# A change to a kernel

A Trainium2 kernel in Tile. Each change is traced through the code before it is run; then its result is given, and at the end why.

## The inputs

From the reference program:

~~~python
D_MODEL = 1024
BATCH = 1
SEQ = 512
DEPTH = 2
M_HEADS = 4
M_DQK = 64
M_DV = 128
M_CHUNK = 64
M_CONV = 4
M_QK_W = M_HEADS * M_DQK
M_V_W = M_HEADS * M_DV
A_HEADS = 8
A_KV_HEADS = 2
A_HEAD_DIM = 64
A_GROUP = A_HEADS // A_KV_HEADS
A_Q_W = A_HEADS * A_HEAD_DIM
A_KV_W = A_KV_HEADS * A_HEAD_DIM
WINDOW = 128
N_BUCKETS = 32
MAX_DISTANCE = 128
N_EXPERTS = 16
N_GROUPS = 4
EXPERTS_PER_GROUP = N_EXPERTS // N_GROUPS
GROUP_SCORE_TOPK = 2
TOP_K = 2
D_EXPERT = 512
IN_SIZES = (M_QK_W, M_QK_W, M_V_W, M_V_W, M_HEADS, M_HEADS,
            A_Q_W, A_KV_W, A_KV_W, D_MODEL, D_MODEL)
D_IN = M_QK_W * 2 + M_V_W * 2 + M_HEADS * 2 + A_Q_W + A_KV_W * 2 + D_MODEL * 2
EPS = 1e-6
NEG_INF = -1e30
kernel_name = 'hybrid_mlstm_swa_groupmoe_block'
_drawn_inputs = setup_inputs
def setup_inputs(seed: int = 0) -> dict:
    key = jax.random.key(seed)
    ks = jax.random.split(key, 23)
    def nrm(k, shape, scale):
        return jax.random.normal(k, shape, jnp.float32) * scale
    return {
        'x': nrm(ks[0], (BATCH, SEQ, D_MODEL), 1.0),
        'c': nrm(ks[1], (BATCH, D_MODEL), 1.0),
        'w_ada': nrm(ks[2], (DEPTH, D_MODEL, 6 * D_MODEL), 0.5 * D_MODEL ** -0.5),
        'b_ada': nrm(ks[3], (DEPTH, 6 * D_MODEL), 0.02),
        'w_norm1': 1.0 + nrm(ks[4], (DEPTH, D_MODEL), 0.02),
        'w_in': nrm(ks[5], (DEPTH, D_MODEL, D_IN), D_MODEL ** -0.5),
        'conv_w': nrm(ks[6], (DEPTH, M_CONV, 2 * M_QK_W), M_CONV ** -0.5),
        'conv_b': nrm(ks[7], (DEPTH, 2 * M_QK_W), 0.02),
        'b_igate': nrm(ks[8], (DEPTH, M_HEADS), 0.1),
        'b_fgate': jnp.linspace(3.0, 6.0, M_HEADS, dtype=jnp.float32)[None, :]
                   + nrm(ks[9], (DEPTH, M_HEADS), 0.1),
        'w_mnorm': 1.0 + nrm(ks[10], (DEPTH, M_V_W), 0.02),
        'sinks': nrm(ks[11], (DEPTH, A_HEADS), 0.5),
        'rel_bias': nrm(ks[12], (N_BUCKETS, A_HEADS), 0.3),
        'w_br_m': nrm(ks[13], (DEPTH, M_V_W, D_MODEL), M_V_W ** -0.5),
        'w_br_a': nrm(ks[14], (DEPTH, A_Q_W, D_MODEL), A_Q_W ** -0.5),
        'w_out': nrm(ks[15], (DEPTH, D_MODEL, D_MODEL), D_MODEL ** -0.5),
        'w_norm2': 1.0 + nrm(ks[16], (DEPTH, D_MODEL), 0.02),
        'w_router': nrm(ks[17], (D_MODEL, N_EXPERTS), D_MODEL ** -0.5),
        'router_bias': nrm(ks[18], (N_EXPERTS,), 0.01),
        'w_gate_e': nrm(ks[19], (DEPTH, N_EXPERTS, D_MODEL, D_EXPERT), D_MODEL ** -0.5),
        'w_up_e': nrm(ks[20], (DEPTH, N_EXPERTS, D_MODEL, D_EXPERT), D_MODEL ** -0.5),
        'w_down_e': nrm(ks[21], (DEPTH, N_EXPERTS, D_EXPERT, D_MODEL), D_EXPERT ** -0.5),
        'w_final': 1.0 + nrm(ks[22], (D_MODEL,), 0.02),
    }
def setup_inputs(seed=0):
    import zlib
    import numpy as np
    out = dict(_drawn_inputs(seed))
    spreads = {}
    factors = {'conv_b': 3.706, 'b_igate': 55.64, 'w_mnorm': 4.455, 'sinks': 5.299, 'w_final': 7.983}
    for name, (base, spread) in spreads.items():
        noise = np.random.default_rng([zlib.crc32(name.encode()), seed]).standard_normal(out[name].shape)
        drawn = base * np.exp(spread * noise) if base else spread * noise
        out[name] = __import__('jax').numpy.asarray(drawn.astype(out[name].dtype))
    for name, factor in factors.items():
        out[name] = (out[name] * factor).astype(out[name].dtype)
    return out
~~~

## The kernel

This version passes the check below. Parts that the changes do not touch are left out, as marked.

~~~python
import math
from collections import deque
from contextlib import ExitStack
import concourse.bass as bass
import concourse.tile as tile
from concourse import mybir
from concourse.bass import ds
from concourse._compat import with_exitstack
import concourse._compat as _compat
def _warn_once_fixed(msg, *args, **kwargs):
    pass
_compat.warn_once_per_call_stack = _warn_once_fixed
# ... lines 13 to 23 left out
OP = mybir.AluOpType
# ... lines 25 to 28 left out
D = 1024
S = 512
NL = 2
# ... lines 32 to 58 left out
KB = 8
TB = 4
# ... lines 61 to 67 left out
def tile_trunk(ctx, tc, x, c, w_ada, b_ada, w_norm1, w_in, conv_w, conv_b, b_igate, b_fgate, w_mnorm,
# ... lines 69 to 71 left out
    V, A, G, T, SP = nc.vector, nc.scalar, nc.gpsimd, nc.tensor, nc.sync
    con = ctx.enter_context(tc.tile_pool(name="con", bufs=1))
    dr = ctx.enter_context(tc.tile_pool(name="dr", bufs=1, space=DRAM))
    pp = ctx.enter_context(tc.tile_pool(name="pp", bufs=8, space=PSUM))
    ringp = ctx.enter_context(tc.tile_pool(name="ring", bufs=3))
    wsp = ctx.enter_context(tc.tile_pool(name="wsp", bufs=3))
    sm = ctx.enter_context(tc.tile_pool(name="sm", bufs=2))
    rsm = ctx.enter_context(tc.tile_pool(name="rsm", bufs=1))
    xq = ctx.enter_context(tc.tile_pool(name="xq", bufs=8))
    xf = x.rearrange("o s d -> (o s) d")
    of = out.rearrange("o s d -> (o s) d")
    def ps(name="ps"):
        return pp.tile([128, 512], F32, tag="ps", name=name)
    def raw_chunk(src, a, eng=None):
        t = ringp.tile([128, 2048], F32, tag="raw", name="raw")
# ... lines 87 to 91 left out
    def hl(n):
        wh = wsp.tile([128, 1024], F32R, tag="wh", name="wh")
        wl = wsp.tile([128, 1024], F32R, tag="wl", name="wl")
        return wh.rearrange("p (a b) -> p a b", a=n), wl.rearrange("p (a b) -> p a b", a=n)
    def mm3(o, lh, ll, rh, rl, start, stop):
        T.matmul(o, lh, rh, start=start, stop=False)
        T.matmul(o, lh, rl, start=False, stop=False)
        return T.matmul(o, ll, rh, start=False, stop=stop)
    def queue(*ins):
        for a, b in zip(ins, ins[1:]):
            tc.add_manual_dep(b.ins, a.ins.name, mybir.DependencyInfo(mybir.DependencyClass.NoSync,
                                                                      mybir.DependencyReason.DATA), reason="queue")
    def dump(name, ap):
        if dbg is not None and name in dbg:
# ... lines 106 to 108 left out
    ident = con.tile([128, 128], F32, name="ident")
    V.tensor_scalar(ident, jp, 0.0, None, op0=OP.is_equal)
    ones1 = con.tile([128, 1], F32, name="ones1")
    V.memset(ones1, 1.0)
    NPR = 48 + 16 + 16 + 4
# ... lines 114 to 117 left out
    T.transpose(pt[:, :8], cr, ident[:8, :8])
    cs = con.tile([128, 8], F32, name="cs")
    A.activation(cs, pt[:, :8], AF.Silu)
    xt = {}
    xd = dr.tile([S, D], F32, name="xd")
    def load_x(src, eng):
        for t in range(TB):
            for i in range(2):
                xt[t, i] = xq.tile([128, 512], F32, tag="xq", name="x")
                eng.dma_start(xt[t, i], src[t * 128:(t + 1) * 128, i * 512:(i + 1) * 512])
# ... lines 128 to 134 left out
    def params_turn(l, pr):
        pt = ps("prT")
        T.transpose(pt[:, :NPR], pr[:NPR], ident[:NPR, :NPR])
        pc = con.tile([128, NPR], F32, name=f"pc{l}")
        V.tensor_copy(pc, pt[:, :NPR])
        pcol.append(pc)
    params_turn(0, params_load(0, wsp.tile([128, D], F32, tag="wh", name="pr0")[:, :128], A))
    load_x(xf, SP)
    h2d = [dr.tile([S, D], F32, name=f"h2d{l}") for l in range(NL)]
    y2d = dr.tile([2 * S, D], F32, name="y2d")
    modd = [dr.tile([4, 8, 128], F32, name=f"modd{l}") for l in range(NL)]
    mc = [con.tile([128, 2, 8], F32, name=f"mc{l}") for l in range(NL)]
    wr = con.tile([128, KB, NE], F32, name="wr")
# ... lines 148 to 152 left out
    before = con.tile([128, 128], BF, name="before")
# ... lines 154 to 163 left out
    wr2 = con.tile([128, NL, KB, NE], F32, name="wr2")
# ... lines 165 to 169 left out
        V.tensor_scalar(identb, jp, 0.0, None, op0=OP.is_equal)
        V.tensor_scalar(before, jp, 0.0, None, op0=OP.is_gt)
        V.tensor_scalar(maskbig, jp, 0.0, 1e30, op0=OP.is_lt, op1=OP.mult)
# ... lines 173 to 190 left out
    def bias_load(t5):
# ... lines 192 to 194 left out
        V.tensor_scalar(antid, sumi, 0.0, None, op0=OP.is_equal)
        bscr = dr.tile([8, 384], F32, name="bscr")
        rbt = sm.tile([8, 32], F32, name="rbt", bufs=1)
# ... lines 198 to 217 left out
    def bias_turn(btile, antid, brs):
        for g, brev in enumerate(brs):
            p = ps("brevT")
            T.matmul(p, antid, brev, start=True, stop=True)
            A.copy(btile.rearrange("p h k -> p (h k)")[:, g * 512:(g + 1) * 512], p)
        G.dma_start(btd, btile)
    class Ada:
        def __init__(self, l, part):
            self.l, self.part, self.i = l, part, 0
            self.acc = wsp.tile([128, D], F32, tag=("acc", "m3")[part % 2], name="acc", bufs=1)
        def step(self):
            i = self.i
            ch = raw_chunk(w_ada[self.l, i * 256:(i + 1) * 256, self.part * D:(self.part + 1) * D]
                           .rearrange("(a p) n -> p a n", p=128), 2)
            for a in range(2):
                kb = 2 * i + a
                if kb == 0:
                    V.tensor_scalar(self.acc, ch[:, a], cs[:, 0:1], None, op0=OP.mult)
                else:
                    V.scalar_tensor_tensor(self.acc, ch[:, a], cs[:, kb:kb + 1], self.acc, op0=OP.mult, op1=OP.add)
            self.i += 1
        def split(self):
            t = [tmp5(n)[:, :512].bitcast(BF) for n in ("adah", "adam", "adal")]
            A.copy(t[0], self.acc)
            V.tensor_sub(self.acc, self.acc, t[0])
            A.copy(t[1], self.acc)
            V.tensor_sub(t[2], self.acc, t[1])
            self.addends = t
        def finish(self):
            l, part = self.l, self.part
# ... lines 248 to 251 left out
            pc = pcol[l]
            bcol = pc[:, part * 8:part * 8 + 8]
            if part == 0:
                V.tensor_add(mc[l][:, 1], p[:, :8], bcol)
                return
            t = mc2[:, part - 3] if part in (3, 4) else sm.tile([128, 8], F32, name="adat")
            V.tensor_add(t, p[:, :8], bcol)
            if part == 1:
                V.scalar_tensor_tensor(mc[l][:, 0], t, 1.0, pc[:, 48:56], op0=OP.add, op1=OP.mult)
                return
            if part == 2:
                V.tensor_scalar(t, t, 0.5, None, op0=OP.mult)
            if part == 4:
                V.scalar_tensor_tensor(t, t, 1.0, pc[:, 56:64], op0=OP.add, op1=OP.mult)
            self.t = t
        def turn(self):
            if self.part < 2:
                return
            tb = self.t[:, :, None].to_broadcast([128, KB, NE])
            if self.part == 4:
                V.tensor_mul(wr2[:, self.l], wr, tb)
            if self.part == 3:
                w3 = sm.tile([128, KB, NE], F32, name="w3", bufs=1)
                V.tensor_mul(w3, wr, tb)
                p = ps("bvec")
                for kb in range(KB):
                    T.matmul(p[:, :NE], onesf, w3[:, kb], start=kb == 0, stop=kb == KB - 1)
                V.tensor_copy(bvec[:, self.l], p[:, :NE])
            p2 = ps("adar")
            T.transpose(p2[:8, :128], self.t, ident)
            r = sm.tile([8, 128], F32, name="adarow")
            V.tensor_copy(r, p2[:8, :128])
            G.dma_start(modd[self.l][self.part - 2], r)
# ... lines 285 to 306 left out
    def mod_row(l, i, t):
        G.dma_start(t, bass.AP(tensor=modd[l].tensor, offset=modd[l].offset + i * 1024, ap=[[0, 128], [1, D]]))
    def rsqrt1(o, v, V=V):
        V.tensor_scalar(o.bitcast(I32), v.bitcast(I32), -0.5, 1597463007.0, op0=OP.mult, op1=OP.add)
        q = sm.tile([128, 3], F32, name="nwc")
        V.tensor_scalar(q[:, 2:3], v, -1.0 / 8192, None, op0=OP.mult)
        a, b = q[:, 0:1], q[:, 1:2]
        V.tensor_scalar(a, o, o, v, op0=OP.mult, op1=OP.mult)
        V.tensor_scalar(b, a, -3.0, o, op0=OP.add, op1=OP.mult)
        V.tensor_scalar(a, b, b, v, op0=OP.mult, op1=OP.mult)
# ... lines 317 to 319 left out
    def rsqrt(o, v, n):
        V.tensor_scalar(o.bitcast(I32), v.bitcast(I32), -0.5, 1597463007.0, op0=OP.mult, op1=OP.add)
        q = sm.tile([128, n], F32, name="nwt", tag=f"nwt{n}")
        for _ in range(3):
            V.tensor_mul(q, o, o)
            V.scalar_tensor_tensor(q, q, -0.5, v, op0=OP.mult, op1=OP.mult)
            last = V.scalar_tensor_tensor(o, q, 1.5, o, op0=OP.add, op1=OP.mult)
        return last
    def rstd(r, s0, s1, V=V):
        v = sm.tile([128, 2], F32, name="msq")
        o = V.tensor_scalar(v[:, 0:1], s0, 1.0 / D, EPS, op0=OP.mult, op1=OP.add)
        V.tensor_scalar(v[:, 1:2], s1, 1.0 / D, v[:, 0:1], op0=OP.mult, op1=OP.add)
        return o, rsqrt1(r, v[:, 1:2], V)
    def rms(tt):
        ss = sm.tile([128, 2], F32, name="ss")
        for i in range(2):
            A.activation(ps("junk"), xt[tt, i], AF.Square, accum_out=ss[:, i:i + 1])
        r = sm.tile([128, 1], F32, name="rstd", bufs=4)
        rstd(r, ss[:, 0:1], ss[:, 1:2])
        return r
# ... lines 340 to 347 stand in the diff
    wts = con.tile([128, 2, TB], F32, name="wts")
    late = con.tile([128, 2, TB], F32, name="late")
    early = con.tile([128, 2, TB], F32, name="early")
    firsts = con.tile([128, TB], F32, name="firsts")
    G.iota(firsts, pattern=[[128, TB]], base=0, channel_multiplier=0, allow_small_or_imprecise_dtypes=True)
    wall = con.tile([128, 2, TB], F32, name="wall")
    gidx0 = con.tile([128, 2], I32, name="gidx0")
    pk = con.tile([128, 2, TB], F32, name="pk")
    rr = con.tile([128, TB], F32, name="rr")
    slot = con.tile([128, NE], I32, name="slot")
    gidx = con.tile([128, NE], I32, name="gidx")
    def mixer(l):
        es = ExitStack()
        tpa = tc.alloc_tile_pool(name=f"tpa{l}", bufs=4, side="right")
        tpb = es.enter_context(tc.tile_pool(name=f"tpb{l}", bufs=31))
        mp = es.enter_context(tc.tile_pool(name=f"mp{l}", bufs=2))
        def t512(name, dt=F32, pool=None):
            return (pool or tpb).tile([128, 512 if pool else 516], dt, tag="t", name=name)
        def t5(name, dt=F32, pool=None):
            return t512(name, dt, pool)[:, :512]
# ... lines 368 to 376 left out
        hts = [[tpa.tile([128, 2048], F32R, tag="raw", name=n).rearrange("p (a b) -> p a b", a=4) for n in ("hh", "hl")]
               for _ in range(2)]
        def make_h(kbs):
            qf, qh, ql = [], [], []
            for kb in kbs:
                if kb not in hps:
                    turn_x(kb)
                p = hps.pop(kb)
                hf = t5("hf")
                a_, b_ = mc[l][:, 0, kb:kb + 1], mc[l][:, 1, kb:kb + 1]
                h_, l_ = [v[:, kb % 4] for v in hts[kb // 4]]
# ... lines 388 to 391 left out
                qh.append(A.copy(h_, hf))
                ql.append(V.tensor_sub(l_, hf, h_))
                hh.append(h_)
                hlo.append(l_)
            if kbs[0] == 0:
                queue(qf[0], qf[2], ql[0], *qf[4:5], ql[1], ql[2], *qf[6:7], *ql[3:])
                queue(qf[1], qh[0], qf[3], qh[1], qh[2], *qf[5:6], *qh[3:5], *qf[7:8], *qh[5:])
            else:
                queue(qf[0], ql[0], qf[2], *ql[1:])
                queue(qh[0], qf[1], qh[1], qf[3], *qh[2:])
# ... lines 402 to 406 left out
        def split(views):
            wh, wl = hl(8)
            for (a, b, src) in views:
                A.copy(wh[:, :, a:b], src)
                (G if "first" in st else V).tensor_sub(wl[:, :, a:b], src, wh[:, :, a:b])
            return wh, wl
        def unitT(wh, wl, p=None, kbs=range(KB)):
            p = ps("winT") if p is None else p
            for kb in kbs:
                mm3(p, wh[:, kb, :], wl[:, kb, :], hh[kb], hlo[kb], kb == 0, kb == KB - 1)
# ... lines 417 to 432 left out
        def body_qk(i):
            def f(w):
                p = st.pop(("qk", i)) if ("qk", i) in st else unitT(*w)
                pc = pcol[l]
                y = t5("cv")
                A.activation(y, p, AF.Identity, scale=pc[:, 64 + 12 + i:64 + 13 + i], bias=pc[:, 80 + i:81 + i])
                for j in range(3):
                    s_ = 3 - j
                    V.scalar_tensor_tensor(y[:, s_:], p[:, :512 - s_], pc[:, 64 + 4 * j + i:65 + 4 * j + i], y[:, s_:],
# ... lines 442 to 446 left out
        def prep_gates():
# ... lines 448 to 451 left out
            for (a, s_) in ((0, 0), (32, 4)):
                A.copy(wh[:, :, a:a + 4], g[:, :, s_:s_ + 4])
                V.tensor_sub(wh[:, :, a + 64:a + 68], g[:, :, s_:s_ + 4], wh[:, :, a:a + 4])
            return wh
        def body_gates(w):
            pg = ps("winT")
            for kb in range(KB):
                T.matmul(pg, w[:, kb], hh[kb], start=kb == 0, stop=False)
                T.matmul(pg, w[:, kb], hlo[kb], start=False, stop=kb == KB - 1)
            p = t5("gp")[0:36]
            A.copy(p, pg[64:100])
# ... lines 463 to 476 left out
            for cc in range(4):
                cs_ = slice(cc * 128, (cc + 1) * 128)
# ... lines 479 to 500 left out
        def prep_tok(key, c0, j):
            def f():
# ... lines 503 to 507 left out
                ch = chq[key][:, (j % 2) * 2:(j % 2) * 2 + 2, :]
                wh, wl = hl(2)
                A.copy(wh, ch)
                (G if "first" in st else V).tensor_sub(wl, ch, wh)
                return wh, wl
            return f
        def body_tok(key, j, fin):
            def f(w):
# ... lines 516 to 518 left out
                for t in range(TB):
                    for a in range(2):
                        kb = 2 * j + a
                        tk = slice(t * 128, (t + 1) * 128)
                        mm3(st[key][t], hh[kb][:, tk], hlo[kb][:, tk], wh[:, a], wl[:, a], kb == 0, kb == KB - 1)
# ... lines 524 to 528 left out
        def fin_v(t, p):
            v = t512(f"v{t}")
            v1[t] = v.rearrange("p (h e) -> p h e", h=4)
            A.copy(v1[t][:, :, 0:128], p.rearrange("p (h e) -> p h e", h=4))
# ... lines 533 to 553 left out
                    t = ringp.tile([128, 2048], F32, tag="raw", name="raw")
# ... lines 555 to 568 left out
        def body_kv(i):
            def f(w):
                p = unitT(*w)
                kvT[i] = t5(f"kv{i}")
                A.copy(kvT[i], p)
            return f
        def turn_va():
            p2 = ps("vaT")
            for t in range(TB):
                T.transpose(p2[:, t * 128:(t + 1) * 128], kvT[1][:, t * 128:(t + 1) * 128], ident)
# ... lines 579 to 619 left out
        if l == 0:
            last = start(t5, make_h, lambda i, kbs, p=None: unitT(*pos["w"][i], p, kbs), unit, st)
        else:
            last = make_h(range(KB))
            with tc.issue_after(tmps["qh"][PQ].ins):
                while pend:
                    o = pend.pop(0)()
            with tc.issue_after(o.ins):
# ... lines 628 to 634 left out
        with tc.issue_after(last.ins):
# ... lines 636 to 647 left out
        def ml_prep():
            p = ps("RTt")
            for t in range(4):
                T.transpose(p[:, t * 128:(t + 1) * 128], st["RT"][:, t * 128:(t + 1) * 128], ident)
# ... lines 652 to 662 left out
        def ml_a(cc):
            tk = slice(cc * 128, (cc + 1) * 128)
            s_ = [ps("mlS0"), ps("mlS1")]
            w_ = ps("mlW")
            for h in range(4):
                r_ = slice((h % 2) * 64, (h % 2) * 64 + 64)
# ... lines 669 to 682 left out
            if cc < 3:
                p = ps("ktok")
                for j in range(2):
                    T.transpose(p[:, j * 128:(j + 1) * 128], qkT[2 + j][:, tk], ident)
                kt = t5("ktok")[:, :256]
                A.copy(kt, p[:, :256])
# ... lines 689 to 692 left out
        def ml_b(cc):
            tk = slice(cc * 128, (cc + 1) * 128)
# ... lines 695 to 697 left out
            if cc:
                for h in range(4):
                    r_ = slice((h % 2) * 64, (h % 2) * 64 + 64)
# ... lines 701 to 718 left out
        def ml_c(cc):
# ... lines 720 to 733 left out
            rsqrt(r, dd, 4)
# ... lines 735 to 738 left out
        def ml_d(cc):
            hm = st["hm", cc]
            p = ps("hmT")
            for h in range(4):
                T.transpose(p[:, h * 128:(h + 1) * 128], hm[:, h * 128:(h + 1) * 128], ident)
            t = xq.tile([128, 512], F32, tag="xq", name=f"hmT{cc}")
            A.copy(t, p)
# ... lines 746 to 780 left out
        def at_b(n):
            P = st["P", n]
            PT = {}
            for kk in range(0 if n else 1, 2):
                for g in range(2):
                    p = ps("PT")
                    for i in range(4):
                        T.transpose(p[:, i * 128:(i + 1) * 128], P[g][:, i, kk * 128:(kk + 1) * 128], ident)
                    PT[kk, g] = t5("PTs")
                    A.copy(PT[kk, g], p)
            st["PT", n] = PT
        def at_c(n):
# ... lines 793 to 798 left out
            A.copy(haT[n], p)
# ... lines 800 to 830 left out
        def splitT(key, src):
            for i in range(4):
                h_, l_ = t5("bh", F32R), t5("bl", F32R)
                for n in range(4):
                    s_ = src[n][:, i * 128:(i + 1) * 128]
                    A.copy(h_[:, n * 128:(n + 1) * 128], s_)
                    V.tensor_sub(l_[:, n * 128:(n + 1) * 128], s_, h_[:, n * 128:(n + 1) * 128])
                bh[key, i], bl[key, i] = h_, l_
# ... lines 839 to 855 left out
        def br_chunk(key, half):
            if key == "m":
                bch[key] = raw_chunk(w_br_m[l, :, half * 512:(half + 1) * 512].rearrange("(a p) n -> p a n", p=128), 4)
                return
            t = ringp.tile([128, 2048], F32, tag="raw", name="raw")
            v = t.rearrange("p (a b) -> p a b", a=4)
            for g in range(2):
                SP.dma_start(v[g * 64:(g + 1) * 64],
                             w_br_a[l, g * 256:(g + 1) * 256, half * 512:(half + 1) * 512]
# ... lines 865 to 874 left out
        mt = [tpa.tile([128, 2048], F32R, tag="raw", name="mt").rearrange("p (k a b) -> p k a b", k=2, a=8) for _ in range(TB)]
# ... lines 876 to 906 left out
        g1b = wsp.tile([128, D], F32, tag="acc", name="g1b", bufs=1)
# ... lines 908 to 924 left out
        def residual(t, half, p):
            hs = slice(half * 512, (half + 1) * 512)
# ... lines 927 to 943 left out
        for t in range(TB):
# ... lines 945 to 962 left out
            last = residual(t, 1, p)
# ... lines 964 to 1001 left out
    class Router:
# ... lines 1003 to 1009 left out
            self.g2 = wsp.tile([128, D], F32, tag="m3", name="g2", bufs=1)
# ... lines 1011 to 1018 left out
        def scale(self, t, i):
            if i == 0:
                self.h[t] = wsp.tile([128, D], F32, tag="wl", name="h2")
            hs = slice(i * 512, (i + 1) * 512)
            V.tensor_mul(self.h[t][:, hs], xt[t, i], self.A2[:, hs])
        def h2(self, t):
# ... lines 1025 to 1027 left out
            else:
                for i in range(2):
                    hs = slice(i * 512, (i + 1) * 512)
# ... lines 1031 to 1038 left out
                self.hT[t] = wsp.tile([128, D], F32, tag="wh", name="h2T").rearrange("p (a b) -> p a b", a=8)
# ... lines 1040 to 1152 left out
        def slots(self, t0, n):
            if t0 == 0:
                self.sp = ps("slots")
# ... lines 1156 to 1159 left out
            if t0 + n == TB:
                pv = self.sp[:, :2 * NE].rearrange("p (e o) -> p e o", o=2)
# ... lines 1162 to 1165 left out
    def moe(l, raw2, rt):
# ... lines 1167 to 1257 left out
        def turn_small(e):
            XT = mpx.tile([128, D], F32, tag="XT", name="XT", bufs=2)[:, :512]
# ... lines 1260 to 1270 left out
        def gateup_small(e, mid):
            XT = stt["XT", e]
            p = ps("gu")
            for half in range(2):
# ... lines 1275 to 1277 left out
                for i in range(4):
                    kb = 4 * half + i
                    for g in range(2):
                        stt["gl"] = T.matmul(p[g * 64:g * 64 + 64], XT[:, kb], chs[g][:, i], start=kb == 0, stop=kb == KB - 1)
# ... lines 1282 to 1289 left out
        def turn_act_small(e):
            a_ = stt["act", e]
            p = ps("aT")
            for i in range(4):
                T.transpose(p[:, i * 64:(i + 1) * 64], a_[:64, i * 128:(i + 1) * 128], ident[:64, :64])
            aT = wsp.tile([128, D], F32, tag="acc", name="aT", bufs=1)[:, :256]
            A.copy(aT, p[:, :256])
            stt["aT", e] = aT
        def down_small(e):
            aT = stt["aT", e]
            wd = pair_of_chunks()
            Y = w4(e)
# ... lines 1302 to 1306 left out
            for q in range(2):
                r_, qs = slice(q * 64, q * 64 + 64), slice(q * 512, (q + 1) * 512)
# ... lines 1309 to 1312 left out
        def turn(e, XT=None):
            if e in SMALL:
                return turn_small(e)
            if XT is None:
                XT = [mpx.tile([128, D], F32R, tag="XT", name=n, bufs=2).rearrange("p (a b) -> p a b", a=8) for n in ("XTh", "XTl")]
            for q in range(2):
                p = ps("XT")
                for i in range(4):
                    T.transpose(p[:, i * 128:(i + 1) * 128], X[e % 2][:, (4 * q + i) * 128:(4 * q + i + 1) * 128], ident)
                h_ = XT[0][:, 4 * q:4 * q + 4].rearrange("p a b -> p (a b)")
                A.copy(h_, p)
                o = V.tensor_sub(XT[1][:, 4 * q:4 * q + 4].rearrange("p a b -> p (a b)"), p, h_)
                if "early" in stt:
                    queue(stt.pop("early"), o)
            stt["XT", e] = XT
        def turn_first(splits):
            XT = [mpx.tile([128, D], F32R, tag="XT", name=n, bufs=2).rearrange("p (a b) -> p a b", a=8) for n in ("XTh", "XTl")]
            xf_ = wsp.tile([128, D], F32, tag="acc", name="xf", bufs=1).rearrange("p (a b) -> p a b", a=8)
            for q in range(2):
# ... lines 1332 to 1340 left out
                copied = A.copy(XT[0][:, 4 * q:4 * q + 4], f)
                last = V.tensor_sub(XT[1][:, 4 * q:4 * q + 4], f, XT[0][:, 4 * q:4 * q + 4])
                if q == 0:
                    with tc.issue_after(last.ins):
                        after = splits()
            queue(rt.normed, splits.first, rt.counted, after, last)
            stt["XT", 0] = XT
            return copied, last
        def pair(ch, j, E=V):
            wh, wl = hl(2)
            src = ch[:, 2 * j:2 * j + 2]
            A.copy(wh, src)
            stt["split"] = E.tensor_sub(wl, src, wh)
            return wh, wl
        def gateup(e, mid=None):
            if e in SMALL:
                return gateup_small(e, mid)
            XT = stt["XT", e]
            pg, pu = ps("gate"), ps("up")
            for half in range(2):
                if half and mid is not None:
                    mid()
                chs = [None] * 2 if e == 0 and half == 0 else pair_of_chunks()
                for p, ch in zip((pg, pu), chs):
                    for j in range(2):
                        wh, wl = first.pop(0) if first else pair(ch, j)
                        for a in range(2):
                            kb = 4 * half + 2 * j + a
                            stt["gl"] = mm3(p, XT[0][:, kb], XT[1][:, kb], wh[:, a], wl[:, a], kb == 0, kb == KB - 1)
# ... lines 1370 to 1373 left out
        def turn_act(e):
# ... lines 1375 to 1378 left out
            for i in range(4):
                T.transpose(p[:, i * 128:(i + 1) * 128], a_[:, i * 128:(i + 1) * 128], ident)
            if e in DN:
                aT = wsp.tile([128, D], F32R, tag="acc", name="aT", bufs=1).rearrange("p (k a b) -> p k a b", k=2, a=4)
                h_, l_ = [aT[:, k].rearrange("p a b -> p (a b)") for k in range(2)]
                A.copy(h_, p)
                V.tensor_sub(l_, p, h_)
                stt["aT", e] = aT
                return
            aT = wsp.tile([128, D], F32, tag="acc", name="aT", bufs=1)[:, :512].rearrange("p (a b) -> p a b", a=4)
            A.copy(aT.rearrange("p a b -> p (a b)"), p)
            stt["aT", e] = aT
        def down(e):
# ... lines 1392 to 1395 left out
            Y = w4(e)
# ... lines 1397 to 1416 left out
        def weigh(q, pd, Y, w):
            qs = slice(q * 512, (q + 1) * 512)
            return V.scalar_tensor_tensor(Y[:, qs], pd, w, g2[:, qs], op0=OP.mult, op1=OP.mult)
        def weigh_by_act(q, pd, Y, w):
            qs = slice(q * 512, (q + 1) * 512)
            A.activation(Y[:, qs], pd, AF.Identity, scale=w)
            G.tensor_mul(Y[:, qs], Y[:, qs], g2[:, qs])
        def part(q, Y, hl_, E=G):
            qs = slice(q * 512, (q + 1) * 512)
            a = A.copy(hl_[0][:, q], Y[:, qs])
# ... lines 1427 to 1436 left out
        def pick(e, places):
            es_ = ds(e, 1) if not isinstance(e, int) else slice(e, e + 1)
# ... lines 1439 to 1474 left out
            v = pool.tile([128, 2048], F32, tag="raw", name="oW")
# ... lines 1476 to 1483 left out
        def over_block(chs, first=[], mid=None):
            XT = stt["XT", NE]
            pg, pu = ps("gate"), ps("up")
            for half in range(2):
                for i, p in enumerate((pg, pu)):
                    for j in range(2):
                        wh, wl = first.pop(0) if first else pair(chs[2 * half + i], j)
                        for a in range(2):
                            kb = 4 * half + 2 * j + a
                            stt["gu"] = mm3(p, XT[0][:, kb], XT[1][:, kb], wh[:, a], wl[:, a], kb == 0, kb == KB - 1)
# ... lines 1494 to 1499 left out
            for i in range(4):
                T.transpose(p[:, i * 128:(i + 1) * 128], a_[:, i * 128:(i + 1) * 128], ident)
            A.copy(aT, p)
# ... lines 1503 to 1505 left out
            for q in range(2):
# ... lines 1507 to 1511 left out
                o = part(q, Y, hl_, V if q else G)
            stt["ow"].append(o[1])
            return oh, hl_
        def tail(over):
# ... lines 1516 to 1519 left out
            yk, acc, add = [], {}, []
            rows_of(loh, ltok)
            for t in range(TB):
                y = pools.pop(0).tile([128, 2048], F32, tag="raw", name="yk").rearrange("p (k d) -> p k d", k=2)
                SP.dma_start(y, y2d.rearrange("(k s) d -> s k d", k=2)[t * 128:(t + 1) * 128])
                yk.append(y)
            if l + 1 == NL:
                wf = wsp.tile([128, D], F32, tag="wl", name="wf")
                SP.dma_start(wf, bcast(w_final, D))
# ... lines 1529 to 1532 left out
            def combine(t):
                return [V.scalar_tensor_tensor(xt[t, i], yk[t][:, k, i * 512:(i + 1) * 512], wts[:, k, t:t + 1], xt[t, i],
                                               op0=OP.mult, op1=OP.add)
                        for k in range(int(t in onPE), 2) for i in range(2)]
            def begin(t, halves, ks):
                tk = slice(t * 128, (t + 1) * 128)
                for i in halves:
                    hs = slice(i * 512, (i + 1) * 512)
                    fst = (t, i) not in acc
                    if fst:
                        acc[t, i] = ps("rows")
                    if "k" in ks:
                        T.matmul(acc[t, i], dgk[:, tk], yk[t][:, 0, hs], start=True, stop=False)
                        fst = False
                    for n in range(2):
                        if n in ks:
                            oh, hl_ = add[n]
                            for j in range(2):
                                T.matmul(acc[t, i], oh[:, tk], hl_[j][:, i], start=fst and j == 0,
# ... lines 1552 to 1554 left out
            def sums(t, halves=range(2)):
                for i in halves:
                    qd.append(V.tensor_add(xt[t, i], xt[t, i], acc[t, i]))
                    qa.append(A.activation(xs[t][:, i * 512:(i + 1) * 512], xt[t, i], AF.Square, accum_out=fss[:, i, t:t + 1]))
            def scaled(t):
                r = fr[:, t:t + 1]
                for i in range(2):
                    hs = slice(i * 512, (i + 1) * 512)
                    if l + 1 == NL and t >= 2:
                        V.scalar_tensor_tensor(xs[t][:, hs], xt[t, i], r, wf[:, hs], op0=OP.mult, op1=OP.mult)
                    elif l + 1 == NL:
                        A.activation(xs[t][:, hs], xs[t][:, hs], AF.Identity, scale=r)
                    elif i == 0:
                        A.activation(xs[t][:, hs], xt[t, i], AF.Identity, scale=r)
                    else:
                        V.tensor_scalar(xs[t][:, hs], xt[t, i], r, None, op0=OP.mult)
                if l + 1 == NL:
                    SP.dma_start(of[t * 128:(t + 1) * 128], xs[t])
                else:
                    for i in range(2):
                        SP.dma_start(xd[t * 128:(t + 1) * 128, i * 512:(i + 1) * 512], xt[t, i])
            def norms(ts, after):
                a, b = ts[0], ts[-1] + 1
                with tc.issue_after(after.ins):
                    if l + 1 == NL and b <= 2:
                        for t in ts:
                            for i in range(2):
                                hs = slice(i * 512, (i + 1) * 512)
                                G.tensor_mul(xs[t][:, hs], xt[t, i], wf[:, hs])
                    V.tensor_add(fss[:, 0, a:b], fss[:, 0, a:b], fss[:, 1, a:b])
                    V.tensor_scalar(fss[:, 0, a:b], fss[:, 0, a:b], 1.0 / D, EPS, op0=OP.mult, op1=OP.add)
                    rsqrt(fr[:, a:b], fss[:, 0, a:b], b - a)
# ... lines 1587 to 1590 left out
            if over:
                turn(NE, XO)
                first = [pair(chs[j // 2], j % 2) for j in range(3)]
                with tc.issue_after(stt["split"].ins):
                    for q in range(2):
                        weigh_by_act(q, down_half(q, aT, wd), Y, lw)
                def mid1():
                    lhl = hl(2)
                    add.append((loh, lhl))
                    with tc.issue_after(stt["gu"].ins), tc.issue_after(stt["mul", NE].ins):
                        for q in range(2):
                            part(q, Y, lhl)
# ... lines 1603 to 1607 left out
                with tc.issue_after(stt["mul", NE].ins):
                    for t in range(3):
                        qd += combine(t)
                    last = combine(3)
                    qd += [stt["ow"][0], last[0], stt["ow"][1], last[1]]
                with tc.issue_after(stt["od"].ins):
# ... lines 1614 to 1618 left out
                for t in range(TB):
                    sums(t)
                    if t < 1:
                        qd.insert(-1, last[2])
                        qd.append(last[3])
                    if t % 2:
                        norms((t - 1, t), qd[-1])
                queue(*qd)
                queue(*qa)
            else:
# ... lines 1629 to 1632 left out
                for q in range(2):
# ... lines 1634 to 1637 left out
                    qa.append(part(q, Y, lhl)[0])
# ... lines 1639 to 1645 left out
                for i in range(2):
                    for t in range(2):
                        sums(t, (i,))
                norms((0, 1), qd[-1])
                sums(2)
                sums(3)
                norms((2, 3), qd[-1])
                queue(*qd)
                queue(*qa)
        w0 = [todo.popleft()[0]() for _ in range(2)]
        load(len(rot))
        wt = [[mpx.tile([128, D], F32, tag="w4", name="w0", bufs=2) for _ in range(2)],
              [X[0], mp.tile([128, D], F32, tag="w4", name="w1", bufs=1)]]
# ... lines 1659 to 1664 left out
        with tc.issue_after(rt.sigm.ins):
            for j in range(2):
                A.copy(first[j][0], wt[0][j])
        def splits():
            return V.tensor_sub(first[1][1], wt[0][1], first[1][0])
        with tc.issue_after(rt.normed.ins):
            splits.first = V.tensor_sub(first[0][1], wt[0][0], first[0][0])
        a, v = turn_first(splits)
        with tc.issue_after(a.ins), tc.issue_after(v.ins):
# ... lines 1674 to 1677 left out
        with tc.issue_after(stt["split"].ins):
            order_slots()
        for e in range(NE):
# ... lines 1681 to 1683 left out
            if e + 1 < NE:
                with tc.issue_after(stt["gl"].ins) if e in TGL else ExitStack():
# ... lines 1686 to 1688 left out
            if e == NE - 2:
# ... lines 1690 to 1692 left out
                with tc.issue_after(stt["put"].ins):
# ... lines 1694 to 1696 left out
            if e == NE - 5:
                with tc.issue_after(stt["mul", 1].ins):
# ... lines 1699 to 1702 left out
            if e == NE - 2:
                with tc.issue_after(stt["gl"].ins):
                    over_picked()
            if e == 1:
                with tc.issue_after(stt["mul", e].ins):
# ... lines 1708 to 1711 left out
        for t in sorted(set(KA + KBB)):
            A.activation(dgk[:, t * 128:(t + 1) * 128], ident, AF.Identity, scale=wts[:, 0, t:t + 1])
        fss = sm.tile([128, 2, TB], F32, name="fss", bufs=1)
# ... lines 1715 to 1717 left out
        xs = [mpx.tile([128, D], F32, tag="XT", name="xs", bufs=2) for _ in range(2)] + X
        XO = [mpx.tile([128, D], F32R, tag="w4", name="XO", bufs=2).rearrange("p (a b) -> p a b", a=8) for _ in range(2)]
        fr = sm.tile([128, TB], F32, name="fr", bufs=1)
        if l + 1 < NL:
            wn = w_in[l + 1]
            pre = [(ringp.tile([128, 2048], F32, tag="raw", name="raw"), src.rearrange("(a p) n -> p a n", p=128), a)
                   for src, a in ((wn[0:512, CVM:CVM + 512], 4), (wn[:, CQM:CQM + 256], 8), (wn[512:1024, CVM:CVM + 512], 4))]
            pv = [t_.rearrange("p (a b) -> p a b", a=a) for t_, _, a in pre]
# ... lines 1726 to 1728 left out
        with none.Else():
            with tc.If(n0 == 1) as one:
                tail(True)
            with one.Else():
                V.tensor_scalar(ovl, ovl, 1.0, None, op0=OP.add)
                with tc.For_i(0, n0, 1):
# ... lines 1735 to 1739 left out
                    for t in range(TB):
                        for i in range(2):
                            p = ps("rows")
                            for j in range(2):
                                T.matmul(p, oh[:, t * 128:(t + 1) * 128], hl_[j][:, i], start=j == 0, stop=j == 1)
                            V.tensor_add(xt[t, i], xt[t, i], p)
                tail(False)
        if l + 1 < NL:
            for key, ch, n in (("v", pv[0], 2), ("q", pv[1], 1)):
                if key == "v":
                    preload[l + 1, key, 0] = ch
                else:
                    preload[l + 1, key] = ch
                for j in range(n):
                    src = ch[:, 2 * j:2 * j + 2] if key == "v" else ch[:, :, :128]
                    def f(key=key, j=j, src=src):
                        wh, wl = presplit[l + 1, key, j] = hl(2 if key == "v" else 8)
                        A.copy(wh, src)
# ... lines 1758 to 1766 left out
            preload[l + 1, "v", 2] = pv[2]
        if l + 1 < NL:
            for t in range(TB):
                for kb in range(KB):
                    if t == 0:
                        hps[kb] = ps("hT")
                    T.transpose(hps[kb][:, t * 128:(t + 1) * 128], xs[t][:, kb * 128:(kb + 1) * 128], ident)
# ... lines 1774 to 1778 left out
    ovi = con.tile([1, 2], I32, name="ovi")
    ovn = con.tile([1, 1], I32, name="ovn")
    def overflow_consts():
        for i, pat, base in ((0, [[128, 3], [0, NE]], 128), (1, [[0, 3], [1, NE]], 0), (2, [[1, 3], [0, NE]], 0)):
            G.iota(ovc[0:1, i], pattern=pat, base=base, channel_multiplier=0, allow_small_or_imprecise_dtypes=True)
    def overflow_list(cnp):
        V.tensor_tensor(ovl.rearrange("o (b e) -> o b e", b=3), cnp[0:1, None, :NE].to_broadcast([1, 3, NE]),
                        ovc[0:1, 0].rearrange("o (b e) -> o b e", b=3), op=OP.is_gt)
        cum = sm.tile([1, 3 * NE], F32, name="ocum", bufs=1)
        V.tensor_tensor_scan(cum, ovl, ovl, 0.0, op0=OP.add, op1=OP.bypass)
        V.tensor_copy(ovn, cum[:, 3 * NE - 1:])
        V.tensor_mul(ovl, ovl, cum)
    def overflow_next(posB):
        jk = sm.tile([1, 3 * NE], F32, name="ocum", bufs=1)
        for i in range(2):
            V.scalar_tensor_tensor(jk, ovl, 1.0, ovc[0:1, 1 + i], op0=OP.is_equal, op1=OP.mult, accum_out=ovr[:, i:i + 1])
        V.tensor_copy(ovi, ovr)
        V.tensor_scalar(ovl, ovl, -1.0, None, op0=OP.add)
        for b in range(3):
            V.tensor_scalar(posB[:, b], pk.rearrange("p k t -> p (k t)"), -128.0 * (b + 1), None, op0=OP.add)
    def start(t5, make_h, part_unit, unit, st):
        sch = {}
        def load(half):
            for kb in range(KB):
                for part in (0, 1):
                    sch[half, part, kb] = t5("sch")
                    ld = SP.dma_start(sch[half, part, kb], w_ada[0, kb * 128:(kb + 1) * 128,
                                                            part * D + half * 512:part * D + half * 512 + 512])
            return ld
        w0 = w_in[0]
        with tc.issue_after(load(0).ins):
            preload[0, "v", 0] = raw_chunk(w0[0:512, CVM:CVM + 512].rearrange("(a p) n -> p a n", p=128), 4)
            preload[0, "q"] = raw_chunk(w0[:, CQM:CQM + 256].rearrange("(a p) n -> p a n", p=128), 8)
            load(1)
        ssa = sm.tile([128, 2, TB], F32, name="ssa", bufs=1)
        for t in range(TB):
            for i in range(2):
                A.activation(ps("junk"), xt[t, i], AF.Square, accum_out=ssa[:, i, t:t + 1])
# ... lines 1817 to 1863 stand in the diff
        last = make_h(range(4, 8))
        for i in range(2):
            st["qk", i] = part_unit(i, range(4, 8), p[i])
        return last
    for l in range(NL):
        ada_q.extend([(l, p) for p in range(2, 6)] + ([(1, 0), (1, 1)] if l == 0 else []))
        m = mixer(l)
        if dbg is not None and f"xm{l}" in dbg:
            for t in range(TB):
                for i in range(2):
                    SP.dma_start(dbg[f"xm{l}"][t * 128:(t + 1) * 128, i * 512:(i + 1) * 512], xt[t, i])
        if dbg is not None and dbg.get("stop") == l:
            return
        moe(l, *m)
        if dbg is not None and f"xe{l}" in dbg:
            for t in range(TB):
                for i in range(2):
                    SP.dma_start(dbg[f"xe{l}"][t * 128:(t + 1) * 128, i * 512:(i + 1) * 512], xt[t, i])
_INS = ['x', 'c', 'w_ada', 'b_ada', 'w_norm1', 'w_in', 'conv_w', 'conv_b', 'b_igate', 'b_fgate', 'w_mnorm',
        'sinks', 'rel_bias', 'w_br_m', 'w_br_a', 'w_out', 'w_norm2', 'w_router', 'router_bias',
        'w_gate_e', 'w_up_e', 'w_down_e', 'w_final']
def kernel(**inputs):
# ... lines 1886 to 1896 left out
    o = nc.dram_tensor("out_0_dram", (1, S, D), F32, kind="ExternalOutput").ap()
# ... lines 1898 to 1901 left out
~~~

## The check

Each version is built for the chip and then run in the instruction-level simulator with its race detector on. The run must end, and the outputs must be finite and agree with the reference within bounds. A version can fail by a data race, a semaphore race, a deadlock, NaN or inf, wrong values, a read of memory that it has not written, or a refusal by the build. The simulator fills memory that was never written with NaN and refuses most reads of bytes that still belong to an earlier tile. Tile gives a tile its slot at its first write; tiles of one tag take their slots in the order in which the code first writes them, while other ready work may be reordered; a deadlock over slots is found when the kernel is built.

## Change 1, to the kernel above

~~~diff
--- before.py
+++ after.py
@@ -340,8 +340,9 @@
     hps = {}
     def turn_x(kb):
         hps[kb] = ps("hT")
-        for t in range(TB):
-            T.transpose(hps[kb][:, t * 128:(t + 1) * 128], xt[t, kb // 4][:, (kb % 4) * 128:(kb % 4 + 1) * 128], ident)
+        o = [T.transpose(hps[kb][:, t * 128:(t + 1) * 128], xt[t, kb // 4][:, (kb % 4) * 128:(kb % 4 + 1) * 128], ident)
+             for t in range(TB)]
+        return o[0], o[-1]
     preload, presplit, pend = {}, {}, []
     maskb = con.tile([128, TB, NE], BF, name="maskb")
     top = con.tile([128, 2, TB, NE], F32, name="top")
@@ -1817,47 +1818,55 @@
         r4 = sm.tile([128, TB], F32, name="r4", bufs=1)
         V.tensor_add(ssa[:, 0], ssa[:, 0], ssa[:, 1])
         V.tensor_scalar(ssa[:, 0], ssa[:, 0], 1.0 / D, EPS, op0=OP.mult, op1=OP.add)
-        last = rsqrt(r4, ssa[:, 0], TB)
+        rsqrt(r4, ssa[:, 0], TB)
         for t in range(TB):
             A.activation(xt[t, 0], xt[t, 0], AF.Identity, scale=r4[:, t:t + 1])
             G.tensor_scalar(xt[t, 1], xt[t, 1], r4[:, t:t + 1], None, op0=OP.mult)
-        for kb in range(4):
-            turn_x(kb)
-        accs = [wsp.tile([128, D], F32, tag=k, name="acc", bufs=1) for k in ("acc", "m3")]
         pc = pcol[0]
+        csz = t5("csz")[:, :KB * 32].rearrange("p (a b) -> p a b", a=KB)
+        V.memset(csz, 0.0)
+        V.tensor_copy(csz[:, :, 0], cs)
+        two = sm.tile([128, 2], F32, name="two", bufs=1)
+        V.memset(two, 0.0)
+        for i in range(2):
+            V.memset(two[64 * i:64 * i + 64, i:i + 1], 1.0)
+        sums = {}
         def add_up(half, kbs):
-            hs = slice(half * 512, (half + 1) * 512)
+            if half not in sums:
+                sums[half] = ps("adap")
             for kb in kbs:
                 for part in range(2):
-                    ch, acc = sch[half, part, kb], accs[part][:, hs]
-                    if kb == 0:
-                        V.tensor_scalar(acc, ch, cs[:, 0:1], None, op0=OP.mult)
-                    else:
-                        V.scalar_tensor_tensor(acc, ch, cs[:, kb:kb + 1], acc, op0=OP.mult, op1=OP.add)
+                    g = 2 * part + kb % 2
+                    o = T.matmul(sums[half][32 * g:32 * g + 32], csz[:, kb], sch[half, part, kb], start=kb < 2, stop=kb >= KB - 2)
+            return o
         def collapse(half):
+            rows = t5("adarows")
+            A.copy(rows, sums[half])
             p = ps("adac")
             t = sm.tile([128, 4], F32, name="adat4")
             f0 = 4 * half
-            for part in range(2):
-                for f in range(4):
-                    T.matmul(p[:, part * 4 + f:part * 4 + f + 1], accs[part][:, (f0 + f) * 128:(f0 + f + 1) * 128], ones1,
-                             start=True, stop=True)
-            V.tensor_add(mc[0][:, 1, f0:f0 + 4], p[:, 0:4], pc[:, f0:f0 + 4])
-            V.tensor_add(t, p[:, 4:8], pc[:, 8 + f0:12 + f0])
+            for f in range(4):
+                T.matmul(p[:, 2 * f:2 * f + 2], rows[:, f * 128:(f + 1) * 128], two, start=True, stop=True)
+            pv = p[:, 0:8].rearrange("p (f k) -> p k f", k=2)
+            V.tensor_add(t, pv[:, 1], pc[:, 8 + f0:12 + f0])
             V.scalar_tensor_tensor(mc[0][:, 0, f0:f0 + 4], t, 1.0, pc[:, 48 + f0:52 + f0], op0=OP.add, op1=OP.mult)
-        add_up(0, range(2))
-        with tc.issue_after(last.ins):
-            add_up(0, range(2, KB))
+            V.tensor_add(mc[0][:, 1, f0:f0 + 4], pv[:, 0], pc[:, f0:f0 + 4])
+        o = add_up(0, range(5))
+        for kb in range(4):
+            h_ = turn_x(kb)
+            if kb == 0:
+                queue(o, h_[0])
+        queue(h_[1], add_up(0, range(5, KB)))
         collapse(0)
         last = make_h(range(4))
         st["first"] = True
         unit()
         unit()
         del st["first"]
+        add_up(1, range(4))
         p = [part_unit(0, range(4))]
         turn_x(4)
-        with tc.issue_after(last.ins):
-            add_up(1, range(KB))
+        add_up(1, range(4, KB))
         collapse(1)
         turn_x(5)
         p.append(part_unit(1, range(4)))
~~~

### Trace

1. Hunks in diff order.
 - `turn_x`: the four transposes of one `hT` PSUM tile are collected, and the first and last are returned.
 - `last = rsqrt(...)` becomes a bare call. The `accs` tiles (pool `wsp`, tags `acc` and `m3`) go, and the four early `turn_x` calls move.
 - New `csz`: `t5("csz")`, tag `t` of pool `tpb`, seen as [128, 8, 32]. New `two`: [128, 2] in `sm`.
 - `add_up`: VectorE multiply-adds become matmuls into `sums[half]`, tag `ps`, at partitions `32 * g`.
 - `collapse`: new `rows = t5("adarows")`, tag `t`. Matmuls go against `two`, and `pv` is a strided PSUM view.
 - Schedule: `add_up(0, range(5))`, four `turn_x`, two `queue` edges, the rest of half 0, then half 1 cut 4 + 4 with no `issue_after`.

2. `turn_x`. Callers that ignore the result, such as `turn_x(kb)` in `make_h`, are unaffected. `o[0]` and `o[-1]` are instructions, and `queue` reads `.ins` of its arguments. `hps[kb]` is still filled in all four 128-column quarters, since `TB = 4`. Closed.

3. Removed names. Was `last` from `rsqrt` used later? Its users were the two `issue_after(last.ins)` lines around `add_up`, both removed. `last = make_h(range(4))` and then `last = make_h(range(4, 8))` feed the return. `accs` has no remaining reader in the printed lines of `start`. Closed.

4. Values in `add_up`. `csz[:, kb]` is [128, 32] with column 0 equal to `cs[:, kb]` and zeros elsewhere, after `V.memset(csz, 0.0)` and `V.tensor_copy(csz[:, :, 0], cs)`.
 - kb=0: part 0 gives g=0, part 1 gives g=2, both with start true.
 - kb=1: g=1 and g=3, start true.
 - kb=4: g=0 and g=2, neither start nor stop.
 - kb=7: g=1 and g=3, stop true.
 Each quadrant sees one start and four matmuls.

 Does one group's start wipe another's bits in the shared bank? The Trainium skill's PSUM page confines the cleared zero region on trn2 to the bank and the quadrants written, and groups in different quadrants of a bank are independent. Each g is its own quadrant. Closed by `g = 2 * part + kb % 2`.

 All output starts (0, 32, 64, 96) are column tile positions that the Trainium skill's TensorE page allows. K is the full 128 rows, so no two different row tiles meet in the bank.

5. Values in `collapse`. `rows` copies all 128 partitions, each written by some g, so no unwritten PSUM is read. Row 32g holds a partial sum and the other rows are zero. `two` column 0 is one on partitions 0 to 63 (g=0, 1: part 0) and column 1 on 64 to 127 (part 1).

 The output `p[:, 2 * f:2 * f + 2]` holds part 0 then part 1, so `pv[:, 1]` is part 1, added to `pc[:, 8 + f0:...]`, and `pv[:, 0]` is part 0, added to `pc[:, f0:...]`. This is the old meaning. Each f sets start, which clears bits but not earlier columns' data, and each product is one matmul. Each VectorE add has one PSUM input. Closed.

6. `queue` edges. `queue(o, h_[0])` puts the first transpose of `turn_x(0)` after the kb=4, part 1 matmul. `queue(h_[1], add_up(0, range(5, KB)))` puts the kb=7, part 1 matmul after the last transpose of `turn_x(3)`. Both run along code order on TensorE, so these two edges alone form no cycle.

7. PSUM slots. Before `collapse(0)`, `sums[0]` and four `hT` make five live tiles of eight, and `adac` is first written only after `A.copy(rows, sums[half])`, the last use of `sums[0]`. The earlier `junk` tiles have no reader. Later `sums[1]`, p[0], `hT` 4 and `adac` are followed by `hT` 5 and p[1], while `sums[1]` ends at `A.copy(rows, sums[half])`. The printed part shows no shortage here; what `unit()` holds is partly left out.

8. SBUF slots of tag `t`. `t5` calls `(pool or tpb).tile(..., tag="t")`, and the pool is `tc.tile_pool(name=f"tpb{l}", bufs=31)`. Who takes these slots before `csz`?
 - `load(0)`: KB=8 times 2 parts, each `sch[half, part, kb] = t5("sch")` with an `SP.dma_start`. That is 16 tiles.
 - `load(1)`: 16 more, called inside `with tc.issue_after(load(0).ins)`, before any line of the changed block.
 The total is 32 `sch` tiles against 31 slots. The last, `sch[1, 1, 7]`, therefore needs a slot handed back by an earlier tile of tag `t`.

9. Does the passing code resolve the count of 32 against 31? Its `add_up(0, range(2))` read `ch` on VectorE with `cs[:, 0:1]` into `accs`, which live in `wsp`, so none of its operands came from tag `t`. After the kb=0 read of `sch[0, 0, 0]` that slot was free, and the 32nd DMA could take it. The count of 31 was sufficient only because the readers of half 0 needed no new slot of the tag.

10. The same question after the change. The only reader of `sch[0, part, kb]` is `T.matmul(sums[half][...], csz[:, kb], sch[half, part, kb], ...)`. Its stationary operand needs `V.memset(csz, 0.0)`, the first write of `csz`. `csz` is allocated by `t5("csz")`, at the earliest the 33rd tile of tag `t`.

 Tiles of one tag are first written in code order, so the memset cannot take a slot ahead of the DMA into `sch[1, 1, 7]`. The chain:
 - DMA into `sch[1, 1, 7]` waits for a free slot of tag `t`.
 - The 31 slots hold `sch` tiles 0 to 30. Each is released only after its accessors, the matmuls of `add_up`.
 - The first of those, kb=0 part 0, waits for `csz`.
 - `csz` waits for its turn and slot, behind `sch[1, 1, 7]`.
 This is a cycle.

11. Can anything break it? Could earlier `t` tiles help? Any allocated before `start` could only return slots up to the total of 31, which the 32 `sch` tiles still exceed. Could the scheduler move the memset up? VectorE is idle enough, but the slot order within the tag forbids it. Could half 1 tiles be released first? Their matmuls also read `csz`. The `issue_after` around `load(1)` only orders the loads and frees nothing. The suspicion stands.

12. `adarows` comes later in the tag and, after the half 0 matmuls, would find released slots, so it adds no separate fault. `two` sits in `sm`, grows it by a few bytes and is written in full by its first memset.

13. Weighing. Arithmetic, quadrants and edge directions hold by steps 4 to 6. The slot cycle of step 10 depends on printed counts alone (16 + 16 + `csz` against 31), does not depend on timing, and is met while slots are allocated, before any value exists. The forecast is a deadlock over slots of tag `t`, found when the kernel is built.

Verdict before the run: it deadlocks (chance of passing: 3 in 100).

### Result

The version deadlocked.

~~~text
DeadlockException: Deadlock detected!
Tile wh_434 (needed by I-436, InstTensorCopy from kernel.py::411) is waiting for a slot of tag 'wh' (without tag= or offset=, a tile's tag is its name) of pool 'wsp' (bufs=3); all of that tag's slots are held by wh_394, wh_398, wh_402.
Tile sch_282 (needed by I-283, InstDMACopy from kernel.py::1806) is waiting for a slot of tag 't' of pool 'tpb0' (bufs=31); all of that tag's slots are held by sch_216, sch_218, sch_220, sch_222, sch_224, sch_226, sch_228, sch_230, sch_232, sch_234, sch_236, sch_238, sch_240, sch_242, sch_244, sch_246, sch_252, sch_254, sch_256, sch_258, sch_260, sch_262, sch_264, sch_266, sch_268, sch_270, sch_272, sch_274, sch_276, sch_278, sch_280.
Tile raw_727 (needed by I-728, InstDMACopy from kernel.py::88) is waiting for a slot of tag 'raw' (without tag= or offset=, a tile's tag is its name) of pool 'ring' (bufs=3); all of that tag's slots are held by raw_250, raw_592, raw_606.
If the tiles on a line above must be live at the same time, raise bufs= for their tag or give some of them another tag.
  line 1907, in kernel: with _tile.TileContext(nc) as tc:
~~~

## Trying a fix

Step 10 found it: `sch_282`, the 32nd `sch`, waits while `sch_216` to `sch_280` hold all 31 slots of tag `t` in `tpb0`. `csz` must come from outside that tag; tag `acc` of `wsp`, which the removed `accs` used, adds no space.

~~~diff
--- before.py
+++ after.py
@@ -1824,5 +1824,5 @@
             G.tensor_scalar(xt[t, 1], xt[t, 1], r4[:, t:t + 1], None, op0=OP.mult)
         pc = pcol[0]
-        csz = t5("csz")[:, :KB * 32].rearrange("p (a b) -> p a b", a=KB)
+        csz = wsp.tile([128, D], F32, tag="acc", name="csz", bufs=1)[:, :KB * 32].rearrange("p (a b) -> p a b", a=KB)
         V.memset(csz, 0.0)
         V.tensor_copy(csz[:, :, 0], cs)
~~~

The memset of `csz` no longer queues behind the last `sch`, so the half 0 matmuls can run and free slots. The waits on `wh` and `raw` are likely consequences of the same stall. `csz` holds `acc` until the half 1 matmuls, no longer than `accs` did. The remaining risk is PSUM: if `unit()` keeps four accumulators, `sums[1]`, `p[0]` and `hT` make seven of eight, which still fits. Chance of passing: 83 in 100.

The patched version passed the check.

The run confirms that taking `csz` off tag `t` cures the fault; the quadrant matmuls and the new schedule stay. The patched version was not run on a chip. The cause's "`csz` must come from outside that tag" is too strong: a first write of `csz` ahead of `load(0)` would also break the cycle. `csz` holds `acc` through half 1, as `accs` did. The PSUM count guessed at left-out lines of `unit()`.

## Why change 1 failed

The rule that decides the case is Tile's, stated with the check: tiles of one tag are first written in the order in which the code writes them. A stationary operand that shares a tag with the tiles it is meant to free, and is first written after them in the code, therefore stands behind them.

Before the change, 32 loads stood against the same 31 slots. `add_up` then read `ch` with `cs` into `accs` from `wsp`, so it needed no new slot of tag `t`.

On a chip. The build stops while the instructions are being ordered, so no program exists and nothing reaches a chip.

The trace in hindsight. The forecast was right, by the real cause. Step 10 decided it, resting on the counts of steps 8 and 9.

Step 7 rests in part on the left-out lines of `unit()`, as it says, and the message names no `ps` tile. Step 12's claim that `adarows` "adds no separate fault" is borne out, since the patched version keeps it on tag `t`.

The patched version also keeps the quadrant matmuls, `two` and the strided `pv`, which settles steps 4 and 5 for the check. Step 3 has two false sentences. First, of the two `issue_after(last.ins)` lines only the one around `add_up(0, range(2, KB))` used the `last` of `rsqrt`; the one around `add_up(1, range(KB))` used the `last` of `make_h(range(4))`. Second, only `last = make_h(range(4, 8))` feeds the return; after the change the `last` of `make_h(range(4))` is overwritten unused. The conclusion of step 3 stands, since both `issue_after` lines are removed. Step 9 is false in "none of its operands came from tag `t`": `ch` is a `sch` tile of that tag. What holds is that `add_up` needed no new tile of the tag.

To carry over. When a change makes the readers of a tag's tiles depend on a new tile of that same tag, count the tiles the code first writes before it against `bufs`: if they equal or exceed it and can be freed only by those readers, the new tile must be written before they fill the slots or take its slot from another tag, or `bufs` must be raised.
